# A change to a kernel

A Trainium2 kernel in raw Bass for eight cores. Each change is traced through the code before it is run; then its result is given, and at the end why.

## The reference

~~~python
import jax, jax.numpy as jnp
from jax import lax
import numpy as np
D_MODEL = 1024
BATCH = 16
SEQ = 2048
DEPTH = 1
DEC_BATCH = 32
DEC_SEQ = 32
PAST_LEN = 2048
CHUNK = 64
D_LRU = D_MODEL
N_LRU_HEADS = 16
LRU_BLOCK = D_LRU // N_LRU_HEADS
LRU_C = 8.0
CONV_W = 4
POOL_WINDOWS = (2, 4, 8, 16)
N_POOL_GROUPS = len(POOL_WINDOWS)
D_POOL = D_MODEL // 2
POOL_GROUP = D_POOL // N_POOL_GROUPS
POOL_OUT_GROUP = D_MODEL // N_POOL_GROUPS
POOL_STATE = max(POOL_WINDOWS) - 1
D_PLE = 256
EPS = 1e-6
SPLITS = (D_LRU, 2 * D_LRU, 2 * D_LRU + D_POOL, 2 * D_LRU + D_POOL + D_MODEL,
          2 * D_LRU + D_POOL + 2 * D_MODEL)
IN_COLS = 2 * D_LRU + D_POOL + 3 * D_MODEL
kernel_name = "hybrid_rglru_pool_streaming_step"
def rmsnorm(x, g):
    xf = x.astype(jnp.float32)
    y = xf * lax.rsqrt(jnp.mean(xf * xf, axis=-1, keepdims=True) + EPS)
    return (y * g.astype(jnp.float32)).astype(x.dtype)
def causal_conv(x, state, w, b):
    T = x.shape[1]
    z = jnp.concatenate([state.astype(x.dtype), x], axis=1)
    y = sum(z[:, k:k + T] * w[k] for k in range(CONV_W)) + b
    return y, z[:, -(CONV_W - 1):]
def rg_lru(x, h0, pos0, w_a, b_a, w_i, b_i, lam):
    B, T, _ = x.shape
    xb = x.reshape(B, T, N_LRU_HEADS, LRU_BLOCK)
    r = jax.nn.sigmoid(jnp.einsum('bthi,hij->bthj', xb, w_a).reshape(B, T, D_LRU) + b_a)
    i = jax.nn.sigmoid(jnp.einsum('bthi,hij->bthj', xb, w_i).reshape(B, T, D_LRU) + b_i)
    log_a = -LRU_C * r.astype(jnp.float32) * jax.nn.softplus(-lam.astype(jnp.float32))
    a = jnp.exp(log_a)
    mult = jnp.sqrt(-jnp.expm1(2.0 * log_a))
    pos = (pos0 + jnp.arange(T))[None, :, None]
    mult = jnp.where(pos == 0, 1.0, mult)
    bterm = mult * (i.astype(jnp.float32) * x.astype(jnp.float32))
    bterm = bterm.at[:, 0].add(a[:, 0] * h0.astype(jnp.float32))
    def combine(left, right):
        a1, b1 = left
        a2, b2 = right
        return a1 * a2, a2 * b1 + b2
    _, h = lax.associative_scan(combine, (a, bterm), axis=1)
    return h.astype(x.dtype), h[:, -1].astype(h0.dtype)
def multi_pool(x, state, pos0):
    B, T, _ = x.shape
    z_raw = jnp.concatenate([state.astype(x.dtype), x], axis=1)
    z = z_raw.astype(jnp.float32)
    c = jnp.concatenate([jnp.zeros((B, 1, D_POOL), jnp.float32), jnp.cumsum(z, axis=1)], axis=1)
    pos = pos0 + jnp.arange(T)
    outs = []
    for g, w in enumerate(POOL_WINDOWS):
        sl = slice(g * POOL_GROUP, (g + 1) * POOL_GROUP)
        end = c[:, POOL_STATE + 1:POOL_STATE + 1 + T, sl]
        start = c[:, POOL_STATE + 1 - w:POOL_STATE + 1 - w + T, sl]
        cnt = jnp.minimum(w, pos + 1).astype(jnp.float32)[None, :, None]
        outs.append((end - start) / cnt - z[:, POOL_STATE:, sl])
    pooled = jnp.concatenate(outs, axis=-1).astype(x.dtype)
    return pooled, z_raw[:, -POOL_STATE:].astype(state.dtype)
def mixer_layer(x, p, conv_s, lru_s, pool_s, pos0, norm_mix, w_in, conv_w, conv_b,
                w_rg_a, b_rg_a, w_rg_i, b_rg_i, lru_lambda, w_pool, b_pool, pool_scale,
                w_out, norm_ple, w_ple_gate, w_ple):
    B, T, _ = x.shape
    u = rmsnorm(x, norm_mix)
    proj = u @ w_in
    xl, gl, xp, gp, ml, mp = jnp.split(proj, SPLITS, axis=-1)
    xc, new_conv = causal_conv(xl, conv_s, conv_w, conv_b)
    h, new_lru = rg_lru(xc, lru_s, pos0, w_rg_a, b_rg_a, w_rg_i, b_rg_i, lru_lambda)
    lru_out = h * jax.nn.silu(gl)
    pooled, new_pool = multi_pool(xp, pool_s, pos0)
    pg = jnp.einsum('btgi,gij->btgj', pooled.reshape(B, T, N_POOL_GROUPS, POOL_GROUP), w_pool) + b_pool
    pool_out = pg.reshape(B, T, D_MODEL) * pool_scale * jax.nn.silu(gp)
    merged = jax.nn.sigmoid(ml) * lru_out + jax.nn.sigmoid(mp) * pool_out
    x = x + merged @ w_out
    gate = jax.nn.sigmoid(rmsnorm(x, norm_ple) @ w_ple_gate)
    x = x + gate * (p @ w_ple)
    return x, new_conv, new_lru, new_pool
def setup_inputs(seed: int = 0) -> dict:
    key = jax.random.key(seed)
    ks = jax.random.split(key, 32)
    f32 = jnp.float32
    nrm = lambda k, shape, s: jax.random.normal(k, shape, f32) * s
    a0 = jax.random.uniform(ks[13], (DEPTH, D_LRU), f32, 0.9, 0.999)
    s = a0 ** (1.0 / LRU_C)
    lru_lambda = jnp.log(s) - jnp.log1p(-s)
    return {
        "x_prompt": nrm(ks[0], (BATCH, SEQ, D_MODEL), 1.0),
        "x_sample": nrm(ks[1], (DEC_BATCH, DEC_SEQ, D_MODEL), 1.0),
        "p_prompt": nrm(ks[2], (DEPTH, BATCH, SEQ, D_PLE), 1.0),
        "p_sample": nrm(ks[3], (DEPTH, DEC_BATCH, DEC_SEQ, D_PLE), 1.0),
        "state_conv": nrm(ks[4], (DEPTH, DEC_BATCH, CONV_W - 1, D_LRU), 1.0),
        "state_lru": nrm(ks[5], (DEPTH, DEC_BATCH, D_LRU), 0.5),
        "state_pool": nrm(ks[6], (DEPTH, DEC_BATCH, POOL_STATE, D_POOL), 1.0),
        "norm_mix": 1.0 + nrm(ks[7], (DEPTH, D_MODEL), 0.05),
        "w_in": nrm(ks[8], (DEPTH, D_MODEL, IN_COLS), D_MODEL ** -0.5),
        "conv_w": nrm(ks[9], (DEPTH, CONV_W, D_LRU), CONV_W ** -0.5),
        "conv_b": nrm(ks[10], (DEPTH, D_LRU), 0.02),
        "w_rg_a": nrm(ks[11], (DEPTH, N_LRU_HEADS, LRU_BLOCK, LRU_BLOCK), LRU_BLOCK ** -0.5),
        "b_rg_a": nrm(ks[12], (DEPTH, D_LRU), 0.02),
        "w_rg_i": nrm(ks[14], (DEPTH, N_LRU_HEADS, LRU_BLOCK, LRU_BLOCK), LRU_BLOCK ** -0.5),
        "b_rg_i": nrm(ks[15], (DEPTH, D_LRU), 0.02),
        "lru_lambda": lru_lambda,
        "w_pool": nrm(ks[16], (DEPTH, N_POOL_GROUPS, POOL_GROUP, POOL_OUT_GROUP), POOL_GROUP ** -0.5),
        "b_pool": nrm(ks[17], (DEPTH, N_POOL_GROUPS, POOL_OUT_GROUP), 0.02),
        "pool_scale": 1.0 + nrm(ks[18], (DEPTH, D_MODEL), 0.1),
        "w_out": nrm(ks[19], (DEPTH, D_MODEL, D_MODEL), D_MODEL ** -0.5),
        "norm_ple": 1.0 + nrm(ks[20], (DEPTH, D_MODEL), 0.05),
        "w_ple_gate": nrm(ks[21], (DEPTH, D_MODEL, D_MODEL), D_MODEL ** -0.5),
        "w_ple": nrm(ks[22], (DEPTH, D_PLE, D_MODEL), D_PLE ** -0.5),
        "final_norm": 1.0 + nrm(ks[23], (D_MODEL,), 0.05),
    }
def reference(x_prompt, x_sample, p_prompt, p_sample, state_conv, state_lru, state_pool,
              norm_mix, w_in, conv_w, conv_b, w_rg_a, b_rg_a, w_rg_i, b_rg_i, lru_lambda,
              w_pool, b_pool, pool_scale, w_out, norm_ple, w_ple_gate, w_ple, final_norm):
    dt = x_prompt.dtype
    bp = x_prompt.shape[0]
    hp, hs = x_prompt, x_sample
    conv_p_l, lru_p_l, pool_p_l = [], [], []
    conv_s_l, lru_s_l, pool_s_l = [], [], []
    for i in range(DEPTH):
        wts = (norm_mix[i], w_in[i], conv_w[i], conv_b[i], w_rg_a[i], b_rg_a[i], w_rg_i[i],
               b_rg_i[i], lru_lambda[i], w_pool[i], b_pool[i], pool_scale[i], w_out[i],
               norm_ple[i], w_ple_gate[i], w_ple[i])
        hp, cp, lp, pp = mixer_layer(
            hp, p_prompt[i],
            jnp.zeros((bp, CONV_W - 1, D_LRU), dt),
            jnp.zeros((bp, D_LRU), state_lru.dtype),
            jnp.zeros((bp, POOL_STATE, D_POOL), dt),
            0, *wts)
        hs, cs, ls, ps = mixer_layer(
            hs, p_sample[i], state_conv[i], state_lru[i], state_pool[i],
            PAST_LEN, *wts)
        conv_p_l.append(cp); lru_p_l.append(lp); pool_p_l.append(pp)
        conv_s_l.append(cs); lru_s_l.append(ls); pool_s_l.append(ps)
    y_prompt = rmsnorm(hp, final_norm)
    y_sample = rmsnorm(hs, final_norm)
    return (y_prompt, y_sample,
            jnp.stack(conv_p_l, 0), jnp.stack(lru_p_l, 0), jnp.stack(pool_p_l, 0),
            jnp.stack(conv_s_l, 0), jnp.stack(lru_s_l, 0), jnp.stack(pool_s_l, 0))
~~~

## The kernel

This version passes the check below. Parts that the changes do not touch are left out, as marked.

~~~python
import numpy as np
from contextlib import ExitStack
import concourse.bass as bass
import concourse.mybir as mybir
from concourse.bass_utils import run_bass_kernel_spmd
F32 = mybir.dt.float32
BF16 = mybir.dt.bfloat16
AF = mybir.ActivationFunctionType
ALU = mybir.AluOpType
NCORES = 8
EPS = 1e-6
D = 1024
IN_COLS = 5632
NPAIR = IN_COLS // 256
PRM = dict(window=60000.0, lim=100000.0, lag=20000.0, penw=2.0, slack=100.0, evac=0, p2=0, c2=0.5,
           a2=0.95, an=0.2, cs=10000, wl=20000.0, pes=10.0, late=tuple(range(9)), wq='sp', wd=6000.0, pet=2,
           a1=-20000.0, host=7, sc=0.5, slag=20000.0, hb=2, lb=2, ws=14, sl=3000.0, sy=1500.0, sw=3000.0, pg=16000.0,
           dl=500.0, inf=1.0, wa=6000.0, wp=60000.0, rf=2, rw=4, gm=1000.0, xl=0.0, gl=0.0, xp=0.0, gp=0.0, ml=0.0, mp=0.0, tn=0.0, dvn=0.0, tab=1300.0, wg=(-1, 0, 2, 4, 5, 6, 7), wbn=40000.0, fl=45000.0, fm=300.0, nr=5, nu=3, nx=3, ac=3)
ORDER = {}
class Buf:
    __slots__ = ("name", "last_w", "readers", "sem", "cnt", "psum", "alt")
    def __init__(self, name):
        self.name = name
        self.psum = name.startswith("fb")
        self.alt = None
        self.last_w = None
        self.readers = []
        self.sem = None
        self.cnt = 0
class Op:
    __slots__ = ("eng", "fn", "deps", "needed", "count", "sem", "waits", "knows", "is_dma", "lane")
    def __init__(self, eng, fn, is_dma=False, lane=None):
        self.eng = eng
        self.fn = fn
        self.deps = []
        self.needed = is_dma
        self.count = 0
        self.sem = None
        self.waits = []
        self.knows = None
        self.is_dma = is_dma
        self.lane = lane
class Prog:
    ENGS = ("pe", "act", "dve", "pool", "sp")
    def __init__(self, nc, es):
        self.nc = nc
        self.es = es
        self.ops = []
        self.lanes = []
    def _add(self, o, reads, writes):
        deps = {}
        for b in reads:
# ... lines 53 to 64 left out
        for p, kind in deps.values():
            if p is o:
                continue
            if (not p.is_dma) and (not o.is_dma) and p.eng == o.eng:
                if o.eng == "pe":
                    continue
            if p.is_dma and o.is_dma and p.lane is o.lane and kind == "waw":
                continue
            o.deps.append(p)
            p.needed = True
        for b in reads:
            if b in writes:
                continue
            if o.is_dma:
                b.readers = [r for r in b.readers if not (r.is_dma and r.lane is o.lane)]
            else:
                b.readers = [r for r in b.readers if r.is_dma or r.eng != o.eng]
            b.readers.append(o)
        for b in writes:
            b.last_w = o
            b.readers = []
        self.ops.append(o)
        return o
    def op(self, eng, fn, reads=(), writes=()):
        return self._add(Op(eng, fn), list(reads), list(writes))
    def dma(self, fn, lane, reads=(), writes=(), queue="sp"):
        if not any(l is lane for l in self.lanes):
            self.lanes.append(lane)
        return self._add(Op(queue, fn, is_dma=True, lane=lane), list(reads), list(writes))
    def finalize(self):
        nc, es = self.nc, self.es
        engsem = {e: es.enter_context(nc.semaphore("sem_" + e)) for e in ("pe", "act", "dve", "pool")}
        for i, ln in enumerate(self.lanes):
            ln.sem = es.enter_context(nc.semaphore("lane%d" % i))
# ... lines 99 to 102 left out
        for o in self.ops:
            K = known[o.eng]
# ... lines 105 to 120 left out
            if o.is_dma:
                o.lane.cnt += 16
                o.count = o.lane.cnt
                o.sem = o.lane.sem
                o.knows = dict(K)
            elif o.needed:
                engcnt[o.eng] += 1
                o.count = engcnt[o.eng]
                o.sem = engsem[o.eng]
                o.knows = dict(K)
            per[o.eng].append(o)
        self.stats = {e: len(per[e]) for e in per}
        self.stats["waits"] = nwaits
        dmas = [o for o in self.ops if o.is_dma]
        late = []
        for o in dmas[-8:]:
            if not any(o.lane is ln for ln in late):
                late.append(o.lane)
        early = [ln for ln in self.lanes if ln.cnt and not any(ln is q for q in late)]
        def emit(eng_handle, ops, final=False):
            for i, o in enumerate(ops):
                if final and i == len(ops) - 2:
                    for ln in early:
                        eng_handle.wait_ge(ln.sem, ln.cnt)
# ... lines 145 to 151 left out
            if final:
                for e, s in engsem.items():
                    if engcnt[e]:
                        eng_handle.wait_ge(s, engcnt[e])
                for ln in late:
                    eng_handle.wait_ge(ln.sem, ln.cnt)
        block = es.enter_context(nc.Block())
        @block.sync
        def _(e):
            emit(e, per["sp"], final=True)
        @block.tensor
        def _(e):
            emit(e, per["pe"])
        @block.scalar
        def _(e):
            emit(e, per["act"])
        @block.vector
        def _(e):
            emit(e, per["dve"])
        @block.gpsimd
        def _(e):
            emit(e, per["pool"])
class Slot:
    def __init__(self, ap, name, nsub=1, limit=None):
        self.ap = ap
        self.bufs = [Buf("%s.%d" % (name, i)) for i in range(nsub)]
        self.free_at = 0.0
        self.limit = limit
class V:
    __slots__ = ("pool", "slot", "uses", "end", "lw", "rd", "nom", "born", "want")
    def __init__(self, pool=None, slot=None):
        self.pool = pool
        self.slot = slot
        self.uses = 0
        self.end = 0.0
        self.nom = 0.0
        self.born = False
        self.want = None
        self.lw = {}
        self.rd = {}
    @property
    def ap(self):
        return self.slot.ap
class Node:
    __slots__ = ("eng", "cost", "fns", "reads", "writes", "nom", "tset", "npred", "succs", "ready", "end", "vs",
                 "queue", "nbytes", "seq", "lane", "holds", "ops", "start", "port", "alt", "soft", "nb", "gates", "paced", "tag")
LAT = {"pe": 270.0, "act": 220.0, "dve": 190.0, "pool": 260.0, "sp": 60.0}
TABLE = 1300.0
SPC = 450.0
class Sched:
    def __init__(self, P):
        self.P = P
        self.nodes = []
        self.pools = {}
        self.births = {}
        self.reserve = {}
        self.beat = []
        self.tag = ""
        self.pe_end = 0.0
        self.fill = None
    def pool(self, name, slots, reserve=0):
        self.pools[name] = list(slots)
        self.reserve[name] = reserve
    def val(self, pool):
        return V(pool=pool)
    def fits(self, v):
        return [x for x in self.pools[v.pool] if (v.want is None and (x.limit is None or v.nom < x.limit)) or
                v.want is x]
    def node(self, eng, cost, fns, reads=(), writes=(), nom=0.0, tset=None, nbytes=0, queue=None, lane=None,
             holds=(), alt=None, soft=0.0, nb=0.0, gates=(), paced=False):
        n = Node()
        n.nb = nb
        n.gates = list(gates)
        n.paced = paced
        n.soft = soft
        n.alt = alt
        n.eng, n.cost, n.tset = eng, cost, tset
        if eng != "pe" and any((r[0] if isinstance(r, tuple) else r).pool == "fb" for r in reads):
            nom = nom - PRM["evac"]
        n.tag = self.tag if eng != "pool" or queue is not None else ""
        n.nom = nom = nom + ORDER.get(n.tag, 0.0)
        n.fns = fns if isinstance(fns, list) else [fns]
        n.nbytes, n.queue, n.lane = nbytes, queue, lane
        n.reads = [r if isinstance(r, tuple) else (r, 0) for r in reads]
        n.writes = [w if isinstance(w, tuple) else (w, 0) for w in writes]
        n.succs, n.npred, n.ready, n.end = [], 0, 0.0, 0.0
        n.port = queue is None and (eng == "pool" or (eng in ("dve", "act") and all(v.pool != "fb" for v, i in n.reads)))
        n.seq = len(self.nodes)
        preds = {}
        for v, i in n.reads:
            p = v.lw.get(i)
            if p is not None:
                preds[id(p)] = p
            if v.pool == "fb":
                for p in v.rd.get(i, ()):
                    if p.eng != eng:
                        preds[id(p)] = p
        for v, i in n.writes:
            p = v.lw.get(i)
            if p is not None:
                preds[id(p)] = p
            for p in v.rd.get(i, ()):
                preds[id(p)] = p
        for v, i in n.reads:
            v.rd.setdefault(i, []).append(n)
        for v, i in n.writes:
            v.lw[i] = n
            v.rd[i] = []
        n.vs = []
        for v, i in n.reads + n.writes:
            if not any(v is q for q in n.vs):
                n.vs.append(v)
        n.holds = list(holds)
        for v in n.vs + n.holds:
            v.uses += 1
        n.ops = []
        for v in n.vs + n.holds:
            if v.pool is not None and not v.born:
                v.born = True
                v.nom = nom
                self.births.setdefault(v.pool, []).append(v)
        for p in n.gates:
            preds[id(p)] = p
        for p in preds.values():
            if p is not n:
                p.succs.append(n)
                n.npred += 1
        self.nodes.append(n)
        return n
    def after(self, n, *preds):
        for p in preds:
            p.succs.append(n)
            n.npred += 1
    def _emit(self, n):
        P = self.P
        rb = [v.slot.bufs[i] for v, i in n.reads]
        wb = [v.slot.bufs[i] for v, i in n.writes]
        if n.eng == "pe":
            gap = n.start - self.pe_end
            if n.start < PRM["fl"] and gap > 500.0:
                for k in range(int((gap - PRM["fm"]) // 215.0)):
                    n.ops.append(P.op("pe", lambda e: e.matmul(
                        n.writes[0][0].ap[:, 0:256], lhsT=self.fill.ap[:, 0:128], rhs=self.fill.ap[:, 0:256],
                        start=True, stop=True), reads=[self.fill.slot.bufs[0]], writes=[wb[0]]))
            self.pe_end = n.end
        for f in n.fns:
            if n.queue is not None:
                ln = n.lane if n.lane is not None else wb[0]
                if n.queue == "pool":
                    if ln.alt is None:
                        ln.alt = Buf(ln.name + "s")
                    ln = ln.alt
                o = P.dma(f, ln, reads=rb, writes=wb, queue=n.queue)
            else:
                o = P.op(n.eng, f, reads=rb, writes=wb)
            n.ops.append(o)
            if n.queue is not None:
                back = [g.ops[-1] for g in n.gates]
                if n.paced:
                    past = [m for m in self.beat[-40:] if m.end <= n.start - PRM["gm"]]
                    if past:
                        back.append(max(past, key=lambda m: m.end).ops[-1])
                for q in back:
                    if not any(q is d for d in o.deps):
                        o.deps.append(q)
                        q.needed = True
        if n.eng == "pe":
            self.beat.append(n)
    def run(self, window):
        pools = self.pools
        free = {e: 0.0 for e in ("pe", "act", "dve", "pool", "sp")}
        dma_free = 0.0
        port_free = 0.0
        cands = {e: [] for e in free}
        todo = sorted(self.nodes, key=lambda n: (n.nom, n.seq))
        tpos = 0
        done = set()
        cur = None
        births = {p: sorted(b, key=lambda v: v.nom) for p, b in self.births.items()}
        def offer(n):
            cands[n.eng].append(n)
            if n.alt is not None:
                cands[n.alt[0]].append(n)
        for n in self.nodes:
            if n.npred == 0:
                offer(n)
        left = len(self.nodes)
        while left:
            while id(todo[tpos]) in done:
                tpos += 1
            lim = todo[tpos].nom + window
            best = None
            for e, cl in cands.items():
# ... lines 345 to 347 left out
                for n in cl:
                    if n.nom > lim:
                        continue
                    s = max(free[e], n.nb, n.ready + n.soft if n.ready else 0.0)
                    if n.port and e != "act":
                        s = max(s, port_free)
                    need = {}
                    ok = True
                    for v in n.vs + n.holds:
                        if v.slot is None:
                            k = need.get(v.pool, 0)
                            need[v.pool] = k + 1
                            fl = self.fits(v)
                            spare = len(fl) - k - 1
                            if spare < 0:
                                ok = False
                                break
                            if v.want is None and spare < self.reserve[v.pool]:
# ... lines 366 to 370 left out
                                if older > spare:
                                    ok = False
                                    break
                            if k < len(n.vs):
                                f = sorted(x.free_at for x in fl)[k]
                                s = max(s, f + n.soft if f else 0.0)
                    if not ok:
                        continue
                    pen = 0.0
                    if e == "act" and n.tset is not None and cur not in n.tset:
                        pen = PRM["tab"]
                    opts.append((s, pen, n))
                if not opts:
                    continue
                m = min(s + pen for s, pen, n in opts)
                pick = min((o for o in opts if o[0] + o[1] <= m + (PRM["slack"] if e == "act" else PRM["pes"])),
                           key=lambda o: (o[2].nom + PRM["penw"] * o[1] + max(0.0, o[0] - free[e]), o[2].seq))
                s, pen, n = pick
                if best is None or s < best[0]:
# ... lines 390 to 392 left out
            cands[n.eng].remove(n)
            if n.alt is not None:
                cands[n.alt[0]].remove(n)
                if e != n.eng:
                    n.eng, n.cost, n.fns = n.alt[0], n.alt[1], [n.alt[2]]
            for v in n.vs + n.holds:
                if v.slot is None:
# ... lines 400 to 432 left out
        self.span = max(free.values())
def act_cost(n, psum=True, ptrs=0, acc=False):
    return (66.0 if psum else 92.0) + 0.835 * n + 78.0 * ptrs + (95.0 if acc else 0.0)
def dve_cost(n, fast=False, ptr=0):
    return 68.0 + n * (0.521 if fast else 1.042) + 62.0 * ptr
def pe_cost(k, n):
    return k * (n / 2.4 + 2.5)
G1C, G2, CW, CB, BA, BI, LAM, BP, PSC = 0, 8, 16, 48, 56, 64, 72, 80, 88
HBA, HBI, HCL, BPS, G2S = 0, 8, 16, 24, 32
SILU, EXP, SQRT, LN = "silu", "exp", "sqrt", "ln"
T_SILU, T_TANH, T_EXP, T_SQRT = (SILU,), (SILU, EXP), (EXP,), (SQRT,)
XL, GL, XP, GP, ML, MP = 0, 4, 8, 10, 14, 18
PAIRS = [XP]
# ... lines 446 to 453 left out
def build_program(stop=None):
    SHIFT = [PRM[q] for q in ("xl", "xl", "gl", "gl", "xp", "gp", "gp", "ml", "ml", "mp", "mp")]
    nc = bass.Bass("TRN2", target_bir_lowering=False, dynamic_dma_scratch_size=8192)
    es = ExitStack()
    P = Prog(nc, es)
    Z = Sched(P)
    def din(name, shape, dt=F32):
        return nc.dram_tensor(name, shape, dt, kind="ExternalInput").ap()
    def dout(name, shape):
        return nc.dram_tensor(name, shape, F32, kind="ExternalOutput").ap()
# ... lines 464 to 483 left out
    d_wsc = nc.dram_tensor("win_bf16", [NPAIR, 128, 2048], BF16, kind="Internal").ap()
    WSC = [V(slot=Slot(d_wsc[m], "wsc%d" % m)) for m in range(NPAIR)]
    def raw(name, shape, dt=F32):
        return es.enter_context(nc.sbuf_tensor(name, shape, dt))[:]
    def fix(name, shape, dt=F32, nsub=1):
        return V(slot=Slot(raw(name, shape, dt), name, nsub))
    def mkpool(name, n, shape, dt=F32, nsub=1, reserve=0):
        Z.pool(name, [Slot(raw("%s%d" % (name, i), shape, dt), "%s%d" % (name, i), nsub) for i in range(n)], reserve)
# ... lines 492 to 494 left out
    WA = fix("wa", [128, 8 * 128], BF16)
    WI = fix("wi", [128, 8 * 128], BF16)
    WPOOL = fix("wpool", [128, 4 * 256], BF16)
    GM = fix("gmbc", [128, 1024], F32, nsub=2)
    G3 = fix("g3bc", [128, 1024], F32)
    IDB = fix("identb", [128, 128], BF16)
    CV = fix("cvec", [128, 96], F32)
    CV2 = fix("cvec2", [128, 40], F32)
    INVC = fix("invc", [128, 4 * 16], F32)
    NEGH = fix("negh", [128, 1], F32)
    SC16 = fix("sc16", [128, 8 * 16], F32)
    SP60 = fix("sp60", [128, 4 * 60], F32)
    CONVH = [fix("convh%d" % c, [128, 3], F32) for c in range(8)]
    HST = [fix("hst%d" % c, [128, 1], F32) for c in range(8)]
    POOLS = [fix("pools%d" % g, [128, 1], F32) for g in range(4)]
    XPW = [fix("xpw%d" % g, [128, 528], F32, nsub=2) for g in range(4)]
    STP = fix("stgp", [128, 92], F32, nsub=20)
    STS = fix("stgs", [128, 4 * 92], F32, nsub=20)
    UTS = fix("uts", [128, 1024], BF16, nsub=8)
    MGS = fix("mgs", [128, 1024], BF16, nsub=8)
# ... lines 515 to 539 left out
    ps_t = es.enter_context(nc.psum_tensor("psum", [128, 8 * 512], F32))
    Z.pool("fb", [Slot(ps_t[:, i * 512:(i + 1) * 512], "fb%d" % i) for i in range(8)], reserve=PRM["rf"])
    LIM = PRM["lim"]
    def lodge(ap, n, pool, width):
        vs_ = []
        for k in range(n):
            a = ap[:, k * width:(k + 1) * width]
            s = Slot(a.bitcast(F32) if pool == "wk" else a, "%sx%d_%d" % (pool, len(Z.pools[pool]), k), 1, LIM)
            Z.pools[pool].append(s)
            v = Z.val(pool)
            v.want = s
            v.uses = 1
            vs_.append(v)
        return vs_
    WOUT = lodge(wout_ap, 8, "wk", 1024)
    WPE = lodge(wpe_ap, 2, "wk", 1024)
    WPG = lodge(wpg_ap, 4, "ring", 2048)
    def nd(*a, **k):
        return Z.node(*a, **k)
    def xb2(v):
        return [(v, 0), (v, 1)]
    def ap_of(dst):
        return dst[0].ap if isinstance(dst, tuple) else dst.ap
    def load(dst, src, nom, nbytes, view=None, queue="sp", reads=(), soft=0.0, nb=0.0, gates=()):
        return nd(queue, {"pool": 560.0, "act": 100.0}.get(queue, SPC),
                  lambda e: e.dma_start(out=view(ap_of(dst)) if view else ap_of(dst), in_=src),
                  reads=list(reads), writes=xb2(dst) if isinstance(dst, V) and dst.pool == "xb" else [dst],
                  nom=nom, nbytes=nbytes, queue=queue, soft=soft, nb=nb, gates=gates,
                  paced=nb > 0)
    tiles = []
    for seq in range(2):
# ... lines 571 to 573 left out
    tiles.append(dict(kind="s", seq=0, st=0, nseg=4, L=32, N=128, nt=1, tok0=0, first=False, last=True,
                      idx=len(tiles)))
    def b_span(S):
        return pe_cost(8, S["N"]) * 44 + pe_cost(24, S["N"])
    def c_span(S):
        return S["nt"] * pe_cost(36, 512)
    def a_span(S):
        return 0.0
    HOST = PRM["host"]
# ... lines 583 to 597 left out
    for i in range(2, 9):
        B = b_span(tiles[i]) if i < 8 else 0.0
        C = c_span(tiles[i - 1]) + (c_span(tiles[0]) if i == 2 else 0.0)
# ... lines 601 to 604 left out
        R = B + C
# ... lines 606 to 624 left out
       nom=-60000, tset=T_SILU)
# ... lines 626 to 642 left out
    Z.fill = UTS
# ... lines 644 to 646 left out
       writes=xb2(GM), nom=-98000, nbytes=30, queue="act")
# ... lines 648 to 654 left out
    def first_x(dst, j):
        n = load(dst, x_src(tiles[j // 4], j % 4), -90000 + 2000 * j, 1650)
        x_first.append(n)
    load(G3, d_final_norm, 150000, 1650, nb=150000)
    nd("dve", 650, lambda e: e.tensor_scalar(out=G3.ap, in0=G3.ap, scalar1=32.0, scalar2=None, op0=ALU.mult),
       reads=[G3], writes=[G3], nom=150000)
    def sample_states():
        Z.tag = "ss"
        n0 = bnom[HOST][0] - 20000.0
        load(SC16, d_scl, n0, 150)
        load(SP60, d_spool, n0, 300)
        for g in range(4):
            nd("dve", 120, lambda e, g=g: e.tensor_reduce(
                out=HS60.ap[:, 4 * g:4 * g + 4],
                in_=sp60_v[:, g, :].rearrange("p (s r) -> p s r", r=15)[:, :, max(0, 15 - 2 ** (g + 1)):15],
                axis=mybir.AxisListType.X, op=ALU.add), reads=[SP60], writes=[HS60], nom=n0)
    def x_src(S, j):
        if S["kind"] == "p":
            return d_xp[S["tok0"] + j * 128:S["tok0"] + (j + 1) * 128, :]
        return d_xs[:, :]
    def p_src(S, j):
        if S["kind"] == "p":
            return d_pp[S["tok0"] // 128 + j]
        return d_ps[0]
    def y_dst(S, j):
        if S["kind"] == "p":
            return o_yp[S["tok0"] + j * 128:S["tok0"] + (j + 1) * 128, :]
        return o_ys[:, :]
    def rstd_ops(st, nom):
        nd("pool", 120, lambda e: e.tensor_scalar(out=st.ap[:, 1:2], in0=st.ap[:, 0:1], scalar1=float(D) * EPS,
                                                  scalar2=None, op0=ALU.add), reads=[st], writes=[st], nom=nom)
        return nd("pool", 510, lambda e: e.tensor_tensor(out=st.ap[:, 1:2], in0=st.ap[:, 1:2], in1=NEGH.ap, op=ALU.pow),
                  reads=[st, NEGH], writes=[st], nom=nom)
    def turn(src, dst, dv, nom, nbytes):
        nd("sp", SPC, lambda e: e.dma_start_transpose(out=dst(), in_=src.ap), reads=xb2(src), writes=dv, nom=nom,
           nbytes=nbytes, queue="sp")
    def seg3(ap2, nseg):
        return ap2.rearrange("p (s l) -> p s l", s=nseg)
    def phase_a(S, js=None, new=True):
        N = S["N"]
        if new:
            UT_ = S["UT"] = UTS if S["kind"] == "s" else Z.val("ut")
            S["ut_v"] = lambda: UT_.ap[:, 0:8 * N].rearrange("p (k n) -> p k n", k=8)
        UT = S["UT"]
        ut_v = S["ut_v"]
        a0, aw = anom[S["idx"]]
        for j in js if js is not None else range(S["nt"]):
            nom = a0 + aw * j / S["nt"]
            x, u, st = Z.val("xb"), Z.val("ub"), Z.val("stat")
            Z.tag = "a%d.%d" % (S["idx"], j)
# ... lines 705 to 708 left out
            junk = Z.val("wk") if S["idx"] < 2 else u
            nd("act", act_cost(1024, False, acc=True),
               lambda e, x=x, st=st, junk=junk: e.activation(
                   out=junk.ap if junk.pool == "ub" else junk.ap.bitcast(BF16), in_=x.ap, func=AF.Square,
# ... lines 713 to 718 left out
            for hf in range(nh):
                w, h_ = 1024 // nh, slice(hf * 1024 // nh, (hf + 1) * 1024 // nh)
                uh = [(u, hf)] if nh == 2 else xb2(u)
                nd("dve", dve_cost(w, ptr=1), lambda e, x=x, u=u, st=st, h_=h_: e.scalar_tensor_tensor(
                    out=u.ap[:, h_], in0=x.ap[:, h_], scalar=st.ap[:, 1:2], in1=GM.ap[:, h_], op0=ALU.mult, op1=ALU.mult),
                   reads=xb2(x) + [st] + xb2(GM), writes=uh, nom=nom)
                if S["idx"] < PRM["pet"]:
                    tb = Z.val("fb")
                    c0, nc_ = hf * 8 // nh, 8 // nh
# ... lines 728 to 732 left out
                    nd("act", act_cost(w), lambda e, dst=dst, src=src: e.activation(out=dst(), in_=src(), func=AF.Copy),
                       reads=[tb], writes=[(UT, j + 4 * hf)] if nh == 2 else [(UT, j), (UT, j + 4)], nom=nom,
                       alt=("dve", dve_cost(w), lambda e, dst=dst, src=src: e.tensor_copy(out=dst(), in_=src())))
            if S["idx"] >= PRM["pet"]:
                turn(u, lambda j=j: ut_v()[:, :, j * 128:(j + 1) * 128], [(UT, j), (UT, j + 4)], nom, 1300)
    wl = {}
    LATE = PRM["late"]
    def w_slot(p, m, nom):
        if (p, m) not in wl:
            s = Z.val("ring")
            old, Z.tag = Z.tag, "w%d.%d" % (p, PAIRS.index(m) // 4)
            late = PAIRS.index(m) in LATE
            if p == 0 or (p == 1 and late):
                k = len(w_first)
                n = load(s, d_w_in[m], -89000.0 + 9000 * k if p == 0 and k < 6 else nom - PRM["wl"], 3100, queue="pool")
                if p == 0:
                    w_first.append(n)
                    want = PRM["wg"][min(k, len(PRM["wg"]) - 1)]
                    if want < 0:
                        pass
                    elif want < len(pow_first):
                        Z.after(n, pow_first[want])
                    else:
                        w_wait.append((n, want))
            else:
                load(s, d_wsc[m], nom - PRM["wl"], 1650, reads=[WSC[m]], soft=PRM["sl"])
            if p == (1 if late else 0):
                nd(PRM["wq"], SPC if PRM["wq"] == "sp" else 560, lambda e, s=s, m=m: e.dma_start(out=d_wsc[m], in_=s.ap),
                   reads=[s], writes=[WSC[m]], nom=nom + PRM["wd"], nbytes=2250, queue=PRM["wq"], soft=PRM["sw"],
                   lane=WSC[m].slot.bufs[0])
            wl[(p, m)] = s
            Z.tag = old
        return wl[(p, m)]
    def proj(S, m, nom, holds=()):
        N = S["N"]
        s = w_slot(S["pass"], m // 2, nom)
        b = Z.val("fb")
        UT, ut_v = S["UT"], S["ut_v"]
        o = (m % 2) * 128
        cuts = 4 if S["idx"] == 0 and PAIRS.index(m // 2) < 1 else 1
        for q in range(cuts):
            a, z = q * N // cuts, (q + 1) * N // cuts
            nd("pe", pe_cost(8, N // cuts), [lambda e, kc=kc, a=a, z=z: e.matmul(
                b.ap[:, a:z], lhsT=s.ap.rearrange("p (k n) -> p k n", k=8)[:, kc, o:o + 128], rhs=ut_v()[:, kc, a:z],
                start=(kc == 0), stop=(kc == 7)) for kc in range(8)],
               reads=[s] + [(UT, j + i) for j in range(q * S["nt"] // cuts, (q + 1) * S["nt"] // cuts) for i in (0, 4)],
               writes=[b],
               nom=nom, holds=holds)
        return b
    def b_start(S):
        N = S["N"]
        MG = S["MG"] = MGS if S["kind"] == "s" else Z.val("mg")
        S["mg_v"] = lambda: MG.ap[:, 0:8 * N].rearrange("p (k n) -> p k n", k=8)
        S["L"] = {}
        S["lw"] = {}
        S["seqL"] = S["L"]
    def lru_p1(S, c, at):
        st_v, ST = st_vs[S["kind"]], STS if S["kind"] == "s" else STP
        nom, nom_gl, nom_ml = at(c), at(8 + c), at(28 + c)
        nseg, L, N = S["nseg"], S["L_"], S["N"]
        sample = S["kind"] == "s"
        acc, tg, tm = Z.val(S["wk"]), Z.val(S["wk"]), Z.val(S["wk"])
        X = Z.val("xw")
        t_xl, t_gl, t_ml, t_gt = ["%s%d.%d" % (q, S["idx"], c // 4) for q in ("xl", "gl", "ml", "gt")]
        Z.tag = t_xl
        b_xl = proj(S, c, nom, [acc, X])
        n_xl = Z.nodes[-1]
        Z.tag = t_gl
        b_gl = proj(S, 8 + c, nom_gl, [tg])
        Z.tag = t_ml
        b_ml = proj(S, 28 + c, nom_ml, [tm])
        Z.tag = t_xl
        W = 3 + L
        def xw():
            return X.ap[:, 0:nseg * W].rearrange("p (s w) -> p s w", s=nseg)
        def xl():
            return seg3(b_xl.ap[:, 0:N], nseg)
        def av():
            return seg3(acc.ap[:, 0:N], nseg)
        if S["first"]:
            n_h = nd("pool", 60, lambda e: e.memset(X.ap[:, 0:3], 0.0), writes=[(X, 1)], nom=nom)
# ... lines 814 to 817 left out
        Z.after(n_h, n_xl)
        nd("act", act_cost(N), lambda e: e.activation(out=xw()[:, :, 3:W], in_=xl(), func=AF.Copy), reads=[b_xl],
           writes=[X], nom=nom)
        nd("act", act_cost(N, ptrs=2), lambda e: e.activation(
# ... lines 822 to 842 left out
        xcb = Z.val("xcb")
        nd("act", act_cost(N, False), lambda e: e.activation(out=xcb.ap[:, 0:N], in_=acc.ap[:, 0:N], func=AF.Copy),
           reads=[acc], writes=[xcb], nom=nom, alt=None if PRM["ac"] & 1 else ("dve", dve_cost(N, True), lambda e: e.tensor_copy(
               out=xcb.ap[:, 0:N], in_=acc.ap[:, 0:N])))
        Z.tag = t_ml
# ... lines 848 to 852 left out
        nd("pe", pe_cost(1, N), lambda e: e.matmul(b_r.ap[:, 0:N], lhsT=wa_v[:, c, :], rhs=xcb.ap[:, 0:N],
                                                   start=True, stop=True), reads=[xcb, WA], writes=[b_r], nom=nom,
           holds=[aa])
        nd("pe", pe_cost(1, N), lambda e: e.matmul(b_i.ap[:, 0:N], lhsT=wi_v[:, c, :], rhs=xcb.ap[:, 0:N],
                                                   start=True, stop=True), reads=[xcb, WI], writes=[b_i], nom=nom,
           holds=[ti])
        nt_ = nd("act", act_cost(N, ptrs=1), lambda e: e.activation(
            out=aa.ap[:, 0:N], in_=b_r.ap[:, 0:N], func=AF.Tanh, scale=0.5, bias=CV2.ap[:, HBA + c:HBA + c + 1]),
                 reads=[b_r, CV2], writes=[aa], nom=nom + 1000 + PRM["tn"], tset=T_TANH)
        nd("act", act_cost(N, ptrs=1), lambda e: e.activation(
            out=ti.ap[:, 0:N], in_=b_i.ap[:, 0:N], func=AF.Tanh, scale=0.5, bias=CV2.ap[:, HBI + c:HBI + c + 1]),
           reads=[b_i, CV2], writes=[ti], nom=nom + 1000 + PRM["tn"], tset=T_TANH)
        nd("dve", dve_cost(N), lambda e: e.scalar_tensor_tensor(
            out=ti.ap[:, 0:N], in0=ti.ap[:, 0:N], scalar=1.0, in1=acc.ap[:, 0:N], op0=ALU.add, op1=ALU.mult),
           reads=[ti, acc], writes=[ti], nom=nom + 1500 + PRM["dvn"])
        S["seqL"][c] = (aa, ti, tm, nt_)
    def lru_p2(cs, nom):
        tr = [S["seqL"][c][3] for S, c in cs]
        ex = []
        for S, c in cs:
            aa, N = S["seqL"][c][0], S["N"]
            Z.tag = "ex%d.%d" % (S["idx"], c // 4)
            n = nd("act", act_cost(N, False, ptrs=2), lambda e, aa=aa, c=c, N=N: e.activation(
                out=aa.ap[:, 0:N], in_=aa.ap[:, 0:N], func=AF.Exp, scale=CV2.ap[:, HCL + c:HCL + c + 1],
                bias=CV2.ap[:, HCL + c:HCL + c + 1]), reads=[aa, CV2], writes=[aa], nom=nom, tset=T_EXP)
            Z.after(n, *[t for t in tr if t is not S["seqL"][c][3]])
            ex.append(n)
        for k, (S, c) in enumerate(cs):
            lru_p3(S, c, [t for t in ex if t is not ex[k]], nom + k)
    def lru_p3(S, c, ex, nom):
# ... lines 883 to 926 left out
    def pool_p1(S, g, nom):
# ... lines 928 to 934 left out
        sw = None if two else Z.val(S["wk"])
        pl = S["PL", g] = Z.val("pl")
        W = 16 + L
        X = XPW[g]
        def xp():
            return seg3(b_xp.ap[:, 0:N], nseg)
        def sv():
            return seg3(sw.ap[:, 0:N], nseg)
        def xw():
            return X.ap[:, 0:nseg * W].rearrange("p (s w) -> p s w", s=nseg)
# ... lines 945 to 995 left out
    def pool_p2(S, g, hf, at):
        N = S["N"]
# ... lines 998 to 1000 left out
        nom, nom_mp = at(20 + cc), at(36 + cc)
# ... lines 1002 to 1023 left out
    def state_out(S, nom):
        Z.tag = "so%d" % S["idx"]
        st_v, ST = st_vs[S["kind"]], STS if S["kind"] == "s" else STP
        nd("sp", SPC, lambda e: e.dma_start(out=o_stp[S["seq"]] if S["kind"] == "p" else o_sts, in_=ST.ap),
           reads=[(ST, i) for i in range(20)], nom=nom + 100, nbytes=200, queue="sp", lane=ST.slot.bufs[0])
    def phase_b(Ss, batch):
        at = {}
# ... lines 1031 to 1052 left out
    def last_block(S, j, nom, xr, u2t, pt, st, tg, eb, fk):
        Q = 4
# ... lines 1055 to 1100 left out
        h2 = slice(512, 1024)
# ... lines 1102 to 1132 left out
               alt=None if PRM["ac"] & 2 else ("dve", dve_cost(1024, True), lambda e, xr=xr, u2=u2: e.tensor_copy(out=u2.ap, in_=xr.ap)))
# ... lines 1134 to 1249 left out
            phase_b([tiles[i]], PRM["lb"] if i == 7 else 4)
# ... lines 1251 to 1260 left out
_CACHE = {}
def _get_program():
    if "nc" not in _CACHE:
        nc, P = build_program()
        _CACHE["nc"] = nc
        _CACHE["stats"] = P.stats
    return _CACHE["nc"]
def kernel(x_prompt, x_sample, p_prompt, p_sample, state_conv, state_lru, state_pool,
# ... lines 1269 to 1273 left out
    cols = lambda a: f(a).reshape(-1, 128).T
# ... lines 1275 to 1304 left out
    R = res.results
    y_prompt = np.concatenate([R[i]["yp"].reshape(2, 2048, 1024) for i in range(NCORES)], axis=0)
    y_sample = np.concatenate([R[i]["ys"].reshape(4, 32, 1024) for i in range(NCORES)], axis=0)
    def states(name, n):
        st = np.concatenate([R[i][name].reshape(-1, 128, 92) if n == 2 else
                             R[i][name].reshape(128, 4, 92).transpose(1, 0, 2) for i in range(NCORES)], axis=0)
        st = st.transpose(0, 2, 1)
        return (st[:, 0:24].reshape(-1, 3, 1024)[None], st[:, 84:92].reshape(-1, 1024)[None],
                st[:, 24:84].reshape(-1, 15, 512)[None])
    ncp, nlp, npp = states("stp", 2)
    ncs, nls, nps = states("sts", 4)
    return tuple(np.ascontiguousarray(a.astype(np.float32)) for a in (y_prompt, y_sample, ncp, nlp, npp, ncs, nls, nps))
~~~

## The check

Each version is built for the chip and then run in the instruction-level simulator with its race detector on. The run must end, and the outputs must be finite and agree with the reference within bounds. A version can fail by a data race, a semaphore race, a deadlock, NaN or inf, wrong values, a read of memory that it has not written, or a refusal by the build. The simulator fills memory that was never written with NaN and refuses most reads of bytes that still belong to an earlier tile.

## Change 1, to the kernel above

~~~diff
--- before.py
+++ after.py
@@ -12,11 +12,76 @@
 D = 1024
 IN_COLS = 5632
 NPAIR = IN_COLS // 256
-PRM = dict(window=60000.0, lim=100000.0, lag=20000.0, penw=2.0, slack=100.0, evac=0, p2=0, c2=0.5,
-           a2=0.95, an=0.2, cs=10000, wl=20000.0, pes=10.0, late=tuple(range(9)), wq='sp', wd=6000.0, pet=2,
-           a1=-20000.0, host=7, sc=0.5, slag=20000.0, hb=2, lb=2, ws=14, sl=3000.0, sy=1500.0, sw=3000.0, pg=16000.0,
-           dl=500.0, inf=1.0, wa=6000.0, wp=60000.0, rf=2, rw=4, gm=1000.0, xl=0.0, gl=0.0, xp=0.0, gp=0.0, ml=0.0, mp=0.0, tn=0.0, dvn=0.0, tab=1300.0, wg=(-1, 0, 2, 4, 5, 6, 7), wbn=40000.0, fl=45000.0, fm=300.0, nr=5, nu=3, nx=3, ac=3)
-ORDER = {}
+PRM = dict(window=76081.776, lim=113076.056, lag=10050.77, penw=1.548, slack=4.921, evac=0, p2=0, c2=0.552, a2=0.944,
+           an=0.2, cs=12784.442, wl=30305.046, pes=49.979, late=[0, 1, 2, 3], wq='sp', wd=6037.115, pet=2,
+           a1=-14793.788, host=7, sc=0.5, slag=24170.975, hb=2, lb=2, ws=14, sl=2966.681, sy=1594.855, sw=2176.42,
+           pg=13578.55, dl=500.0, inf=1.0, wa=6000.0, wp=55540.826, rf=2, rw=4, gm=1000.0, xl=-544.564, gl=-1280.812,
+           xp=291.224, gp=607.324, ml=-525.777, mp=-632.501, tn=1289.017, dvn=-1050.698, tab=400.0,
+           wg=[-1, 0, 2, 4, 5, 6, 7], wbn=40452.849, fl=45000.0, fm=300.0, nr=5, nu=3, nx=3, ac=3)
+ORDER = {"a0.0": -5265, "a0.1": -847, "a0.2": -2424, "a0.3": -3738, "a1.0": -288, "a1.1": -96, "a1.2": 1144,
+         "a1.3": 2073, "a2.0": -14640, "a2.1": -27524, "a2.2": -23623, "a2.3": -28243, "a3.0": 19180, "a3.1": 2531,
+         "a3.2": 28727, "a3.3": 28738, "a4.0": 44888, "a4.1": 27403, "a4.2": 50289, "a4.3": -2090, "a5.0": -59806,
+         "a5.1": 32325, "a5.2": -30503, "a5.3": -29299, "a6.0": 28085, "a6.1": -32740, "a6.2": -29876,
+         "a6.3": -10681, "a7.0": -35121, "a7.1": 36215, "a7.2": 11716, "a7.3": -6502, "a8.0": 2067, "ce0.0": 3064,
+         "ce0.1": -28924, "ce0.2": -25986, "ce0.3": 17027, "ce1.0": 31272, "ce1.1": 21087, "ce1.2": 12902,
+         "ce1.3": 3751, "ce2.0": 15139, "ce2.1": 29450, "ce2.2": 27455, "ce2.3": -270, "ce3.0": 1575, "ce3.1": -2335,
+         "ce3.2": 16161, "ce3.3": 3018, "ce4.0": -35997, "ce4.1": 17970, "ce4.2": 8935, "ce4.3": -9366,
+         "ce5.0": -14532, "ce5.1": -886, "ce5.2": 27393, "ce5.3": 32517, "ce6.0": 13961, "ce6.1": 15915,
+         "ce6.2": 11968, "ce6.3": 4171, "ce7.0": 26575, "ce7.1": 32135, "ce7.2": 19962, "ce7.3": 16211,
+         "ce8.0": 43674, "cf0.0": 65089, "cf0.1": -26744, "cf0.2": 29297, "cf0.3": 17135, "cf1.0": -17752,
+         "cf1.1": 55754, "cf1.2": -15617, "cf1.3": 48221, "cf2.0": 52563, "cf2.1": 47092, "cf2.2": 72698,
+         "cf2.3": 33694, "cf3.0": 75216, "cf3.1": 26960, "cf3.2": 31408, "cf3.3": 62714, "cf4.0": 32896,
+         "cf4.1": 55163, "cf4.2": 54618, "cf4.3": -3026, "cf5.0": 29818, "cf5.1": 36292, "cf5.2": 12900,
+         "cf5.3": 36103, "cf6.0": 25327, "cf6.1": 10378, "cf6.2": 45813, "cf6.3": 29243, "cf7.0": 6559,
+         "cf7.1": 5122, "cf7.2": 71224, "cf7.3": 58269, "cf8.0": 6166, "cl0.0": -66120, "cl0.1": -80337,
+         "cl0.2": -7825, "cl0.3": 1324, "cl1.0": -11666, "cl1.1": 4119, "cl1.2": -70, "cl1.3": -69048,
+         "cl2.0": 10099, "cl2.1": 40462, "cl2.2": 29878, "cl2.3": 9017, "cl3.0": 28679, "cl3.1": 42251,
+         "cl3.2": 39823, "cl3.3": 10087, "cl4.0": 21830, "cl4.1": -4520, "cl4.2": 2685, "cl4.3": -5956,
+         "cl5.0": -20849, "cl5.1": -19920, "cl5.2": -18609, "cl5.3": 15319, "cl6.0": -23385, "cl6.1": 41349,
+         "cl6.2": 130, "cl6.3": -3760, "cl7.0": 3022, "cl7.1": 5371, "cl7.2": 22247, "cl7.3": 53321, "cl8.0": 25597,
+         "co0.0": -29617, "co0.1": -75399, "co0.2": -62000, "co0.3": -48974, "co1.0": 3290, "co1.1": -23000,
+         "co1.2": 9103, "co1.3": -18534, "co2.0": -57497, "co2.1": -3114, "co2.2": -24501, "co2.3": -22106,
+         "co3.0": 3479, "co3.1": -57, "co3.2": -21290, "co3.3": -45813, "co4.0": -19775, "co4.1": -5419,
+         "co4.2": -23999, "co4.3": 519, "co5.0": 11709, "co5.1": -36621, "co5.2": 10618, "co5.3": 11584,
+         "co6.0": -59703, "co6.1": -1784, "co6.2": -10517, "co6.3": 12673, "co7.0": 9257, "co7.1": 15220,
+         "co7.2": -6126, "co7.3": 30839, "co8.0": -33489, "cv": -2037, "ex0.0": 20676, "ex0.1": 28555, "ex1.0": 854,
+         "ex1.1": -16845, "ex2.0": -15645, "ex2.1": -37071, "ex3.0": 5557, "ex3.1": -34734, "ex4.0": 38850,
+         "ex4.1": -28303, "ex5.0": 19026, "ex5.1": 29534, "ex6.0": 337, "ex6.1": -1670, "ex7.0": 12009,
+         "ex7.1": 5457, "ex8.0": -48589, "ex8.1": -14043, "gl0.0": 9980, "gl0.1": -8462, "gl1.0": 17426,
+         "gl1.1": 21611, "gl2.0": 1341, "gl2.1": 11322, "gl3.0": -17032, "gl3.1": 17081, "gl4.0": 4420,
+         "gl4.1": -2396, "gl5.0": 3467, "gl5.1": -3945, "gl6.0": -16602, "gl6.1": -1779, "gl7.0": -1047,
+         "gl7.1": -52112, "gl8.0": 2567, "gl8.1": 3501, "gp0.0": -4504, "gp0.1": -23439, "gp1.0": -2890,
+         "gp1.1": -18946, "gp2.0": -13678, "gp2.1": -14850, "gp3.0": 10497, "gp3.1": 591, "gp4.0": -4164,
+         "gp4.1": 6769, "gp5.0": -43229, "gp5.1": 3627, "gp6.0": 7754, "gp6.1": -10271, "gp7.0": 14266,
+         "gp7.1": 5244, "gp8.0": 2595, "gp8.1": -3145, "gt0.0": 411, "gt0.1": -18269, "gt1.0": -24540, "gt1.1": 8437,
+         "gt2.0": 16304, "gt2.1": 12283, "gt3.0": -40499, "gt3.1": -5389, "gt4.0": -22944, "gt4.1": -27531,
+         "gt5.0": -24058, "gt5.1": 3971, "gt6.0": 24054, "gt6.1": 11385, "gt7.0": -9048, "gt7.1": 19635,
+         "gt8.0": 9322, "gt8.1": -19445, "h0.0": 15551, "h0.1": 15541, "h1.0": 3306, "h1.1": 25464, "h2.0": 51291,
+         "h2.1": -21628, "h3.0": 49900, "h3.1": 19335, "h4.0": 62503, "h4.1": 396, "h5.0": 41597, "h5.1": 676,
+         "h6.0": 14185, "h6.1": 18928, "h7.0": -5670, "h7.1": 40914, "h8.0": -25525, "h8.1": -24185, "ml0.0": 4092,
+         "ml0.1": 6323, "ml1.0": 10539, "ml1.1": 6333, "ml2.0": 17352, "ml2.1": 4236, "ml3.0": -9954,
+         "ml3.1": -34637, "ml4.0": -41336, "ml4.1": -1113, "ml5.0": -676, "ml5.1": 15990, "ml6.0": 9446,
+         "ml6.1": 6141, "ml7.0": -2952, "ml7.1": 5673, "ml8.0": -30206, "ml8.1": 4844, "mp0.0": -2013,
+         "mp0.1": -24479, "mp1.0": -8698, "mp1.1": -14179, "mp2.0": -1459, "mp2.1": 9048, "mp3.0": -122,
+         "mp3.1": -2789, "mp4.0": 13194, "mp4.1": -8179, "mp5.0": 8220, "mp5.1": 7683, "mp6.0": 19154,
+         "mp6.1": -4297, "mp7.0": 1404, "mp7.1": 924, "mp8.0": -8611, "mp8.1": 2127, "so3": 27252, "so7": -35223,
+         "so8": -19281, "sq0.0": 7660, "sq0.1": -40960, "sq1.0": -27513, "sq1.1": 34116, "sq2.0": -46732,
+         "sq2.1": 21838, "sq3.0": -34825, "sq3.1": 37144, "sq4.0": 7649, "sq4.1": 16196, "sq5.0": -14746,
+         "sq5.1": 40299, "sq6.0": -20315, "sq6.1": 5653, "sq7.0": -6893, "sq7.1": -35217, "sq8.0": -31847,
+         "sq8.1": 26944, "ss": -75383, "w0.0": 16814, "w0.1": -23453, "w0.2": -14853, "w0.3": -9982, "w0.4": -25940,
+         "w0.5": -39654, "w1.0": 23493, "w1.1": -44281, "w1.2": -14501, "w1.3": -9928, "w1.4": -16954,
+         "w1.5": -42355, "w2.0": -33811, "w2.1": -27143, "w2.2": -38035, "w2.3": -32587, "w2.4": 3177, "w2.5": 752,
+         "w3.0": 35869, "w3.1": 19073, "w3.2": 6221, "w3.3": -6543, "w3.4": -17243, "w3.5": -13600, "w4.0": -41108,
+         "w4.1": -5164, "w4.2": -14805, "w4.3": -324, "w4.4": 3975, "w4.5": 109, "w5.0": -11684, "w5.1": -14993,
+         "w5.2": -5565, "w5.3": -25537, "w5.4": 5485, "w5.5": -52917, "w6.0": -7979, "w6.1": -19060, "w6.2": -17663,
+         "w6.3": -26168, "w6.4": -12358, "w6.5": -2406, "w7.0": -14660, "w7.1": -19404, "w7.2": -14127,
+         "w7.3": -27511, "w7.4": -634, "w7.5": 10232, "wt": 22880, "xl0.0": -15720, "xl0.1": -5639, "xl1.0": 4675,
+         "xl1.1": -5361, "xl2.0": -5920, "xl2.1": -22992, "xl3.0": -35496, "xl3.1": -7117, "xl4.0": -15676,
+         "xl4.1": -219, "xl5.0": -359, "xl5.1": -5258, "xl6.0": 8941, "xl6.1": 3592, "xl7.0": -9814, "xl7.1": -5244,
+         "xl8.0": -24412, "xl8.1": -3787, "xp0.0": -18524, "xp0.1": -3289, "xp1.0": -8662, "xp1.1": 6562,
+         "xp2.0": -8341, "xp2.1": -2694, "xp3.0": 21788, "xp3.1": -34327, "xp4.0": 18539, "xp4.1": 32841,
+         "xp5.0": 2668, "xp5.1": -40800, "xp6.0": -6484, "xp6.1": 14873, "xp7.0": -825, "xp7.1": -36796,
+         "xp8.0": -23068, "xp8.1": 954}
 class Buf:
     __slots__ = ("name", "last_w", "readers", "sem", "cnt", "psum", "alt")
     def __init__(self, name):
@@ -194,7 +259,7 @@
         return self.slot.ap
 class Node:
     __slots__ = ("eng", "cost", "fns", "reads", "writes", "nom", "tset", "npred", "succs", "ready", "end", "vs",
-                 "queue", "nbytes", "seq", "lane", "holds", "ops", "start", "port", "alt", "soft", "nb", "gates", "paced", "tag")
+                 "queue", "nbytes", "seq", "lane", "holds", "ops", "start", "port", "alt", "soft", "nb", "gates", "paced", "tag", "cols")
 LAT = {"pe": 270.0, "act": 220.0, "dve": 190.0, "pool": 260.0, "sp": 60.0}
 TABLE = 1300.0
 SPC = 450.0
@@ -218,9 +283,10 @@
         return [x for x in self.pools[v.pool] if (v.want is None and (x.limit is None or v.nom < x.limit)) or
                 v.want is x]
     def node(self, eng, cost, fns, reads=(), writes=(), nom=0.0, tset=None, nbytes=0, queue=None, lane=None,
-             holds=(), alt=None, soft=0.0, nb=0.0, gates=(), paced=False):
+             holds=(), alt=None, soft=0.0, nb=0.0, gates=(), paced=False, cols=(0, 256)):
         n = Node()
         n.nb = nb
+        n.cols = cols
         n.gates = list(gates)
         n.paced = paced
         n.soft = soft
@@ -289,9 +355,10 @@
         if n.eng == "pe":
             gap = n.start - self.pe_end
             if n.start < PRM["fl"] and gap > 500.0:
-                for k in range(int((gap - PRM["fm"]) // 215.0)):
+                a, z = n.cols
+                for k in range(int((gap - PRM["fm"]) // (0.84 * (z - a)))):
                     n.ops.append(P.op("pe", lambda e: e.matmul(
-                        n.writes[0][0].ap[:, 0:256], lhsT=self.fill.ap[:, 0:128], rhs=self.fill.ap[:, 0:256],
+                        n.writes[0][0].ap[:, a:z], lhsT=self.fill.ap[:, 0:128], rhs=self.fill.ap[:, 0:z - a],
                         start=True, stop=True), reads=[self.fill.slot.bufs[0]], writes=[wb[0]]))
             self.pe_end = n.end
         for f in n.fns:
@@ -777,7 +844,7 @@
                 start=(kc == 0), stop=(kc == 7)) for kc in range(8)],
                reads=[s] + [(UT, j + i) for j in range(q * S["nt"] // cuts, (q + 1) * S["nt"] // cuts) for i in (0, 4)],
                writes=[b],
-               nom=nom, holds=holds)
+               nom=nom, holds=holds, cols=(a, z) if cuts > 1 else (0, 256))
         return b
     def b_start(S):
         N = S["N"]
~~~

### Trace

1. The hunks in order.
 - `PRM`: new planner numbers. `late` shrinks from `tuple(range(9))` to `[0, 1, 2, 3]`, `lim` goes to 113076.056, `window` to 76081.776, `tab` to 400.0. The counts `nr=5, nu=3, nx=3, ws=14, rf=2, rw=4, pet=2, host=7` stay.
 - `ORDER`: from empty to a nominal-time shift per tag.
 - `Node.__slots__` gains `"cols"`; `node()` gains `cols=(0, 256)` and stores it.
 - `_emit`: filler matmuls write columns a:z of the PSUM bank and read `fill.ap[:, 0:z - a]`; their number uses `0.84 * (z - a)`.
 - `proj`: passes `cols=(a, z) if cuts > 1 else (0, 256)`.
 No allocation, tile shape or kernel input changes.

2. `PRM` as a container. `wg` becomes a list and is used as `PRM["wg"][min(k, len(PRM["wg"]) - 1)]`, with the same seven numbers. `LATE` is printed only in `in LATE`. Lists serve both. The `xl` to `mp` shifts were floats and stay floats.

3. `late`, pass 0, pair index 0 (m = 8). `late` is True, so the load is from `d_w_in[m]` on the pool queue. That DMA casts fp32 to bf16, and the Trainium skill's DMA page ties casting DMAs to GpSimd, so the queue is legal. The store test `p == (1 if late else 0)` is False. In pass 1 it loads from `d_w_in` again and stores to `d_wsc`. In pass 2 the else branch reads `WSC[m]`, which pass 1 wrote.

4. Pair index 4, whose path changes. In pass 0 it loads from `d_w_in`, then `p == 0` creates the store with `reads=[s], writes=[WSC[m]]`. In pass 1 `late` is False, so `load(..., reads=[WSC[m]])` runs. Who writes those bytes first? The pass-0 store node exists before the pass-1 load node if passes are created in rising order, and `v.lw.get(i)` makes it a predecessor. Index 8 behaves the same; index 21 was already on this path.

5. Does the hardware order follow? Store and load are both DMAs on sp, and issue order is not completion order. In `_add` the only DMA pair skipped is `p.lane is o.lane and kind == "waw"`. This pair is a read after write, so `o.deps.append(p)` keeps it, and a lane's count rises by 16 per DMA. The load therefore waits for the store's full increment.

6. Ring reuse. The store reads s on the lane of `WSC[m]`, while a pool load into s uses `ln.alt`. The next load into that slot must wait for the store. The reader list removes only readers of the same lane, and the store's lane belongs to one m, so the store remains a reader. Lines 53 to 64, which turn readers into deps, are left out and unchanged. A write-after-write between `ln` and `ln.alt` is between different lanes, so it is not skipped.

7. `ORDER`: can a shifted nom reverse a true dependency? Example: `h4.0` moves by +62503 while `h5.0` moves by +41597. In `node()` the shift only enters `n.nom`; `preds` comes from `v.lw` and `v.rd` in creation order. `run` offers a node only with `npred` at zero. The state values `HST`, `CONVH` and `XPW` are `fix` values, so declared accesses to them keep creation order whatever nom says. Some bodies (lru_p3, pool_p1) are left out, but their text is unchanged.

8. Slots handed out in another order. `Prog` tracks `Buf` objects of the physical slots in emission order, so a new owner waits for the old owner's readers and last writer. A slot taken by a different value draws its waits from that walk, not from nom.

9. Can the engine queues deadlock? Each op's deps come from ops already added. The extra `back` deps are `g.ops[-1]` of gates, which are predecessors, and members of `self.beat`, already emitted. Every wait from these deps thus points backwards in one total order, which admits no cycle.

10. The final sp wait. `if final and i == len(ops) - 2` waits for lanes absent from the last eight DMAs. If fewer than two of those eight were on sp, an early lane could need a held sp DMA. The final work is tile 8 or tile 7 output on `o_yp` or `o_ys`; stores near the end outnumber loads, and `so7`, `so8` shift by -35223 and -19281, away from the end. The exact tail is not printed, so a small doubt stays.

11. Can the planner itself get stuck? `fits` lets an ordinary value into a lodged slot only if `v.nom < x.limit`, and `lim` and nom both moved. A value above the limit loses those slots, and `spare < self.reserve[v.pool]` leads to a check in lines 366 to 370, left out. A stall would stop the build. Numbers such as 113076.056 look like output of a search that evaluates this planner, which makes a stall unlikely but is not proof.

12. Filler in a cut projection. Tile 0 has N = 512 and `PAIRS.index(m // 2) < 1` holds for m = 16 and 17. Cuts are 0:128, 128:256, 256:384 and 384:512. With a gap over 500 before q = 1, the old filler would write 0:256 over finished columns 0:128. Now it writes 128:256 only, and q = 1 then writes those columns with `start=(kc == 0)`. For q = 3 the filler covers 384:512, the bank's last column.

13. Does the filler's `start=True` hurt finished cuts? The Trainium skill's PSUM page says the first-matmul flag clears written-bits over the bank but leaves data. Cuts 0 to q-1 are complete groups and get no further accumulation, so their values stand. The filler precedes all eight kc matmuls of its own cut, so no open group is broken.

14. Filler operands. lhsT is 128 columns and rhs is 128 or 256 columns of bf16 `UTS` [128, 1024], both inside it; output is 128 or 256 fp32 in one bank. The lambda's `a, z` are locals of one `_emit` call and are not rebound, so late evaluation is safe. The count for width 128 divides by 107.52, for width 256 by 215.04, both positive.

15. Default `cols`. Any other node that adds a second piece to a bank before 45000 would lose columns 0:256. The first-tile transposes take `tb = Z.val("fb")` per half, and both gate matmuls fill their bank in one node. Projections of other pairs are one node. Phase C needs tile 0's whole merge, roughly 44 × 8 matmuls of 216 ns, or 76 µs, so it lies past `fl`.

16. Are the `UTS` bytes written before the first filler? The initial write is in left-out lines. A Pool compute node takes tag "" and is unshifted; another engine under tag `cv` would move by -2037, earlier. The first tile's transposes wait for load, square and power, so fillers placed before those transposes likely come after an early initial write. `a8.0` overwriting `UTS` is ordered through `reads=[self.fill.slot.bufs[0]]`.

17. Weighing. The riskiest new accesses are the pass-1 reads of `d_wsc[m]` for indices 4 to 8, closed by `reads=[WSC[m]]` and the kept read-after-write dep, and the filler in a half-filled bank, closed by `cols=(a, z)`. What remains is a planner stall or a tail wait in unseen lines. The forecast is that the version passes.

Verdict before the run: it passes the check (chance of passing: 90 in 100).

### Result

The version passed the check. It also gave the right result on a Trainium2 chip.

## Why change 1 passed

A near version gave wrong values:

~~~text
output 0 (16, 2048, 1024): relative error 2.469e-02 (under 2e-2 is asked for); farthest at (14, 94, 268): 0.8653014302253723 for 0.14333860576152802
output 1 (32, 32, 1024): relative error 1.798e-03 (under 2e-2 is asked for); farthest at (17, 15, 243): 2.262324571609497 for 2.273885488510132
output 2 (1, 16, 3, 1024): relative error 2.361e-03 (under 2e-2 is asked for); farthest at (0, 12, 2, 890): 1.000135898590088 for 0.9898244738578796
output 3 (1, 16, 1024): relative error 2.441e-03 (under 2e-2 is asked for); farthest at (0, 1, 32): -2.594052314758301 for -2.581803560256958
[cut]
~~~

From that version to this one:

~~~diff
--- before.py
+++ after.py
@@ -260,5 +260,5 @@
 class Node:
     __slots__ = ("eng", "cost", "fns", "reads", "writes", "nom", "tset", "npred", "succs", "ready", "end", "vs",
-                 "queue", "nbytes", "seq", "lane", "holds", "ops", "start", "port", "alt", "soft", "nb", "gates", "paced", "tag")
+                 "queue", "nbytes", "seq", "lane", "holds", "ops", "start", "port", "alt", "soft", "nb", "gates", "paced", "tag", "cols")
 LAT = {"pe": 270.0, "act": 220.0, "dve": 190.0, "pool": 260.0, "sp": 60.0}
 TABLE = 1300.0
@@ -284,7 +284,8 @@
                 v.want is x]
     def node(self, eng, cost, fns, reads=(), writes=(), nom=0.0, tset=None, nbytes=0, queue=None, lane=None,
-             holds=(), alt=None, soft=0.0, nb=0.0, gates=(), paced=False):
+             holds=(), alt=None, soft=0.0, nb=0.0, gates=(), paced=False, cols=(0, 256)):
         n = Node()
         n.nb = nb
+        n.cols = cols
         n.gates = list(gates)
         n.paced = paced
@@ -355,7 +356,8 @@
             gap = n.start - self.pe_end
             if n.start < PRM["fl"] and gap > 500.0:
-                for k in range(int((gap - PRM["fm"]) // 215.0)):
+                a, z = n.cols
+                for k in range(int((gap - PRM["fm"]) // (0.84 * (z - a)))):
                     n.ops.append(P.op("pe", lambda e: e.matmul(
-                        n.writes[0][0].ap[:, 0:256], lhsT=self.fill.ap[:, 0:128], rhs=self.fill.ap[:, 0:256],
+                        n.writes[0][0].ap[:, a:z], lhsT=self.fill.ap[:, 0:128], rhs=self.fill.ap[:, 0:z - a],
                         start=True, stop=True), reads=[self.fill.slot.bufs[0]], writes=[wb[0]]))
             self.pe_end = n.end
@@ -843,5 +845,5 @@
                reads=[s] + [(UT, j + i) for j in range(q * S["nt"] // cuts, (q + 1) * S["nt"] // cuts) for i in (0, 4)],
                writes=[b],
-               nom=nom, holds=holds)
+               nom=nom, holds=holds, cols=(a, z) if cuts > 1 else (0, 256))
         return b
     def b_start(S):
~~~

The fragile place is the cut projection of the first tile. With `cuts = 4`, the four nodes for m = 16, and likewise the four for m = 17 (the xp projection, `PAIRS = [XP]` with XP = 8), fill one PSUM bank per m in columns 0:128, 128:256, 256:384 and 384:512. `_emit` puts filler matmuls before a PE node if the gap exceeds 500 and the start lies before `fl`, and they write that node's own bank.

The near version's fillers always wrote `n.writes[0][0].ap[:, 0:256]` with `start=True`. Before q = 1 that replaced finished columns 0:128; before q = 2 or 3 it replaced 0:256. The later cuts restore only their own columns. Every write is ordered on PE, so no race arises, only wrong values.

Its message fits: output 0 fails at 2.469e-02, farthest at (14, 94, 268). With two prompt sequences per core, batch 14 is the first sequence of its core, and token 94 lies in columns 0:128 of its first tile. The sample output stays at 1.798e-03. Which cut had the gap is not printed.

Here `cols=(a, z) if cuts > 1 else (0, 256)` and `ap[:, a:z]` confine the filler to columns that the node's kc = 0 matmul then overwrites. By the Trainium skill's PSUM page, the first-matmul flag clears bits over the bank, not data. The starting kernel has the unsafe filler too; likely its schedule left no such gap.

The trace in hindsight. The forecast was right. Steps 12 and 13 decided it: they name the overwritten columns and show that finished groups survive the bit clear. Step 6 is false in "removes only readers of the same lane": for a compute op `_add` also drops earlier compute readers of the same engine; the DMA store still stays. Step 7 is too narrow in "the shift only enters `n.nom`": the shifted nom is also stored as `v.nom` of each value at its birth, which `fits` compares with the slot limit; the predecessors are still unaffected. Steps 6, 7, 10, 11, 15 and 16 rest partly on left-out lines, and "stores near the end outnumber loads" and "output of a search" are guesses. The pass settles, for this schedule, the planner stall, the tail wait and the first write of `UTS`.

To carry over. When a change moves a schedule that inserts dummy matmuls into a real output bank, check that the dummy's columns lie inside those the next real matmul overwrites, for every piece of a bank filled by several nodes.
